# A change to a kernel

A Trainium2 kernel in raw Bass. Each change is traced through the code before it is run; then its result is given, and at the end why.

## The inputs

From the reference program:

~~~python
D_MODEL = 1024
BATCH = 1
SEQ = 2048
DEPTH = 1
DEC_BATCH = 8
DEC_SEQ = 4
PAST_LEN = 4096
PAGE_SIZE = 128
N_HEADS = 8
N_KV_HEADS = 2
HEAD_DIM = 64
GROUP = N_HEADS // N_KV_HEADS
ATTN_W = N_HEADS * HEAD_DIM
KV_W = N_KV_HEADS * HEAD_DIM
WINDOW = 128
LRU_W = D_MODEL // 2
LRU_BLOCKS = 8
LRU_BW = LRU_W // LRU_BLOCKS
CONV_W = 4
LRU_C = 8.0
MIX_W = ATTN_W + LRU_W
IN_W = ATTN_W + 2 * KV_W + 2 * LRU_W
Q_END = ATTN_W
K_END = Q_END + KV_W
V_END = K_END + KV_W
X_END = V_END + LRU_W
D_FF = -(-8 * D_MODEL // (3 * 256)) * 256
EPS = 1e-6
NEG = -1e30
kernel_name = "hymba_swa_sink_rglru_decoder_step"
_drawn_inputs = setup_inputs
def setup_inputs(seed: int = 0) -> dict:
    key = jax.random.key(seed)
    ks = jax.random.split(key, 23)
    def nrm(k, shape, scale):
        return jax.random.normal(k, shape, jnp.float32) * scale
    u = jax.random.uniform(ks[16], (DEPTH, LRU_W), jnp.float32, minval=0.9, maxval=0.999)
    return {
        'x_prompt': nrm(ks[0], (BATCH, SEQ, D_MODEL), 1.0),
        'x_sample': nrm(ks[1], (DEC_BATCH, DEC_SEQ, D_MODEL), 1.0),
        'cache_k': nrm(ks[2], (DEPTH, DEC_BATCH, WINDOW, N_KV_HEADS, HEAD_DIM), 1.0),
        'cache_v': nrm(ks[3], (DEPTH, DEC_BATCH, WINDOW, N_KV_HEADS, HEAD_DIM), 1.0),
        'state_conv': nrm(ks[4], (DEPTH, DEC_BATCH, CONV_W - 1, LRU_W), 1.0),
        'state_h': nrm(ks[5], (DEPTH, DEC_BATCH, LRU_W), 0.5),
        'g_mix': 1.0 + nrm(ks[6], (DEPTH, D_MODEL), 0.02),
        'w_in': nrm(ks[7], (DEPTH, D_MODEL, IN_W), D_MODEL ** -0.5),
        'b_in': nrm(ks[8], (DEPTH, IN_W), 0.02),
        'attn_sinks': nrm(ks[9], (DEPTH, N_HEADS), 0.5),
        'conv_w': nrm(ks[10], (DEPTH, CONV_W, LRU_W), CONV_W ** -0.5),
        'conv_b': nrm(ks[11], (DEPTH, LRU_W), 0.02),
        'w_a': nrm(ks[12], (DEPTH, LRU_BLOCKS, LRU_BW, LRU_BW), LRU_BW ** -0.5),
        'b_a': nrm(ks[13], (DEPTH, LRU_W), 0.02),
        'w_i': nrm(ks[14], (DEPTH, LRU_BLOCKS, LRU_BW, LRU_BW), LRU_BW ** -0.5),
        'b_i': nrm(ks[15], (DEPTH, LRU_W), 0.02),
        'lam': jnp.log(u) - jnp.log1p(-u),
        'w_out': nrm(ks[17], (DEPTH, MIX_W, D_MODEL), MIX_W ** -0.5),
        'b_out': nrm(ks[18], (DEPTH, D_MODEL), 0.02),
        'g_ffn': 1.0 + nrm(ks[19], (DEPTH, D_MODEL), 0.02),
        'w_ffn_in': nrm(ks[20], (DEPTH, D_MODEL, 2 * D_FF), D_MODEL ** -0.5),
        'w_ffn_out': nrm(ks[21], (DEPTH, D_FF, D_MODEL), D_FF ** -0.5),
        'g_final': 1.0 + nrm(ks[22], (D_MODEL,), 0.02),
    }
def setup_inputs(seed=0):
    import zlib
    import numpy as np
    out = dict(_drawn_inputs(seed))
    spreads = {}
    factors = {'attn_sinks': 3.665,
     'b_a': 8.0,
     'b_i': 7.953,
     'b_out': 2.689,
     'g_ffn': 3.973,
     'g_final': 2.824}
    for name, (base, spread) in spreads.items():
        noise = np.random.default_rng([zlib.crc32(name.encode()), seed]).standard_normal(out[name].shape)
        drawn = base * np.exp(spread * noise) if base else spread * noise
        out[name] = __import__('jax').numpy.asarray(drawn.astype(out[name].dtype))
    for name, factor in factors.items():
        out[name] = (out[name] * factor).astype(out[name].dtype)
    return out
~~~

## The kernel

This version passes the check below. Parts that the changes do not touch are left out, as marked.

~~~python
import concourse.bass as bass
from concourse import mybir
from contextlib import ExitStack
F32 = mybir.dt.float32
F32R = mybir.dt.float32r
ALU = mybir.AluOpType
ACT = mybir.ActivationFunctionType
P = 128
WINDOW = 128
HEAD = 64
EPS = 1e-6
GELU_K = 0.7978845608028654
GELU_C = 0.044715
CONV_W = 4
# ... lines 15 to 22 left out
    def __init__(self, sem, per_block, step=1, primed=True):
        self.sem, self.per, self.step, self.primed = sem, per_block, step, primed
    def prime(self, eng):
        eng.sem_inc(self.sem, self.per * self.step)
    def wait(self, eng, b, k):
        eng.wait_ge(self.sem, (b * self.per + (self.per if self.primed else 0) + k) * self.step)
    def by(self, ins):
        ins.then_inc(self.sem, self.step)
class Chain:
    def __init__(self, eng, sem):
        self.eng, self.sem, self.n = eng, sem, 0
# ... lines 34 to 41 left out
def hymba_layer(nc, x_p, x_s, cache_k, cache_v, conv_in, h_in, units, vecs, w_a, w_i, sinks_p, sinks_s,
                g_fin, ident_in, dist_in, dist_s_in, per_row,
                y_p, y_s, nk_p, nv_p, nc_p, nh_p, nk_s, nv_s, nc_s, nh_s, d_ff):
    SEQ, DM = x_p.shape[1], x_p.shape[2]
    DB, DT = x_s.shape[0], x_s.shape[1]
    NS = DB * DT
    T = 512
    NB = SEQ // T
    W = T + NS
    QB = T // WINDOW
    KT = DM // P
# ... lines 53 to 57 left out
    FCH = []
# ... lines 59 to 63 left out
    UH = 2 + JT
# ... lines 65 to 67 left out
    UO0 = UH + 2 * LC
    U_O = [UH + 2 * LC + m for m in range(KT)]
    U_IN, U_OUT, at = [], [], UH + 2 * LC + KT
# ... lines 71 to 74 left out
    NU = at
# ... lines 76 to 89 left out
    with ctx:
        ctx.enter_context(nc.allow_non_contiguous_dma("small state vectors"))
        top = [-(-nc.sbuf_base // 64) * 64]
        def place(name, shape, dt=F32, at=None):
            size = 4
            for s in shape[1:]:
                size *= s
            size = -(-size // 64) * 64
            where = top[0] if at is None else at[0]
            t = nc.alloc_sbuf_tensor_at(name, list(shape), dt, offset=where)
            if at is None:
                top[0] += size
            else:
                at[0] += size
            return t
        raw_at = [top[0]]
# ... lines 106 to 108 left out
        w_lo = place("w_lo", [P, RING, KT * P], F32R)
        xT = place("xT", [P, KT, W])
        h_at = [top[0]]
        hT = place("hT", [P, KT, W])
# ... lines 113 to 119 stand in the diff
        kT = place("kT", [P, WINDOW + W])
        vT_s = place("vT_s", [P, NS])
        v_tok = place("v_tok", [P, 1 + QB, P])
        ident = place("ident", [P, P])
        ones = place("ones", [P, P])
        dist = place("dist", [P, 2 * WINDOW])
        b_at = [top[0]]
        dist_b = place("dist_b", [P, 2 * WINDOW])
        mixs = place("mixs", [P, KT, NS], at=b_at)
        sinks = place("sinks", [P, NH])
        gates_w = place("gates_w", [P, 2, LC, P])
        gfin = place("gfin", [P, DM])
        vec = place("vec", [P, vecs.shape[1]])
        rows = place("rows", [P, 4])
        sink_s = place("sink_s", [P, NKV])
        lru_c = place("lru_c", [P, 4, LC])
# ... lines 136 to 141 stand in the diff
        ssum = place("ssum", [P, W])
        rinv = place("rinv", [P, W])
        mx = place("mx", [P, 2, NH // 2])
        nm = place("nm", [P, 2, NH // 2])
# ... lines 146 to 149 left out
        std_t = place("std_t", [P, QB + 1])
        rstd_t = place("rstd_t", [P, QB + 1])
# ... lines 152 to 157 left out
        xs_b = place("xs_b", [P, LC, (CONV_W - 1) * DB + NS])
        ys_b = place("ys_b", [P, LC, NS])
        HH = NH // 2
        hs0 = place("hs0", [P, LC, DB])
        r = top[0]
        x_at = [r]
        x_tok = place("x_tok", [P, QB, DM])
# ... lines 165 to 167 left out
        top[0] = max(top[0], a2[0])
# ... lines 169 to 177 left out
        sq = place("sq", [P, 2, W], at=a3)
        x_n = (th, gt, a32[:, 0], a32[:, 1])
        top[0] = max(top[0], a3[0])
# ... lines 181 to 187 left out
        y_tok = place("y_tok", [P, 2, DM], at=a2)
        ssum_y = place("ssum_y", [P, W], at=a2)
        top[0] = max(top[0], a2[0])
# ... lines 191 to 220 left out
        bank = [ctx.enter_context(nc.psum_tensor(f"bank{i}", [P, 512], F32)) for i in range(8)]
        G = bank[0:3]
        S = bank[3:5]
        TB = bank[5:7]
        V = bank[7]
        def sem(name):
            return ctx.enter_context(nc.semaphore(name))
# ... lines 228 to 233 left out
        gemm_done = Signal(sem("gemm_done"), NU)
        gemm_half = sem("gemm_half")
        read_in = Signal(sem("read_in"), UO0)
        read_in_half = sem("read_in_half")
        freed = Signal(sem("freed"), NU - UO0)
        freed_half = sem("freed_half")
# ... lines 240 to 249 left out
        sqy_ready = Signal(sem("sqy_ready"), KT)
        sqy_added = Signal(sem("sqy_added"), KT)
        stath_done = Signal(sem("stath_done"), 1)
        staty_done = Signal(sem("staty_done"), 1)
# ... lines 254 to 262 left out
        stdy_ready = Signal(sem("stdy_ready"), 1)
# ... lines 264 to 290 left out
        gate_tanh = Signal(sem("gate_tanh"), NF)
        act_f = Signal(sem("act_f"), NF)
        act_hi = Signal(sem("act_hi"), NF)
# ... lines 294 to 299 stand in the diff
        zeroed = sem("zeroed")
        setup_act = sem("setup_act")
        setup_done = sem("setup_done")
# ... lines 303 to 306 left out
        state_out = sem("state_out")
        ys_out = sem("ys_out")
        smp_pe = sem("smp_pe")
        smp_act = sem("smp_act")
        smp_dve = sem("smp_dve")
# ... lines 312 to 328 left out
        N_STATE_OUT = CONV_W - 1 + 3
# ... lines 330 to 338 left out
        def units_read(eng, b, k):
            if 0 < k <= UO0:
                read_in.wait(eng, b, k)
            else:
                freed.wait(eng, b, k - UO0 if k > 0 else k)
# ... lines 344 to 350 left out
        def splits_before(b, u):
            b, u = b + u // NU, u % NU
            return u if b == 0 else NU + (b - 1) * (NU - KEEP) + max(0, u - KEEP)
        def raw_landed(b, u):
            b, u = b + u // NU, u % NU
# ... lines 356 to 358 left out
            rest = [k for k in range(KEEP, NU) if k % RAW == i]
            return 16 * (sum(transfers[i::RAW]) + (b - 1) * len(rest) + sum(k <= u for k in rest))
        def slot(b, u):
            b, u = b + u // NU, u % NU
# ... lines 363 to 371 left out
        assert KEEP % 4 == 2 and NU % RING == 0 and KEEP % RING == 1 and RAW_LAST % 4 == 1
        def stored(u):
            return 32 * (u // RING + 1)
# ... lines 375 to 380 stand in the diff
            def load_raw(b, u):
                n = splits_before(b, u)
                if n >= RAW:
                    sp.wait_ge(w_ready, n - RAW + 1)
                if b > 0 and KEEP <= u < KEEP + RAW:
                    gemm_done.wait(sp, b, RAW_LAST + 1)
                n = kt_of[u] * P
                raw, src, landed = w_raw[:, u % RAW, :], units[u], raw_in[u % RAW]
                if u not in U_O:
                    sp.dma_start(raw[:, 0:n], src[:, 0:n]).then_inc(landed, 16)
                    return
                sp.dma_start(raw[:, JT * P:n], src[:, JT * P:n]).then_inc(landed, 16)
                for g in range(NKV):
                    for c in range(2):
                        k = 2 * g + c
                        sp.dma_start(
                            raw[g * HEAD:(g + 1) * HEAD, 2 * c * P:2 * (c + 1) * P].rearrange("d (o m) -> d o m", o=2),
                            src[:, k * P:(k + 1) * P].rearrange("(o d) m -> d o m", o=2)).then_inc(landed, 16)
            def store_parts(u):
                sp.wait_ge(w_ready, u + 1)
                sp.dma_start(keep[u, 0], w_hi[:, u % RING, :].bitcast(F32)).then_inc(kept_out[u % RING], 16)
                sp.dma_start(keep[u, 1], w_lo[:, u % RING, :].bitcast(F32)).then_inc(kept_out[u % RING], 16)
            def load_parts(b, u):
                if u == 1:
                    sp.wait_ge(w_ready, splits_before(b, 0))
                elif u < 4:
                    gemm_done.wait(sp, b, (-2, None, -1, 0)[u])
                elif u == KEEP - 1:
                    gemm_done.wait(sp, b, u - 3 + 1)
                else:
                    gemm_done.wait(sp, b, u - 4 + 1)
                landed = kept_in[slot(b, u)]
                hi, lo = parts(b, u)
                sp.dma_start(hi.bitcast(F32), keep[u, 0]).then_inc(landed, 16)
                sp.dma_start(lo.bitcast(F32), keep[u, 1]).then_inc(landed, 16)
            for u in range(NU):
# ... lines 417 to 419 left out
            for u in range(KEEP - RING, KEEP):
                sp.wait_ge(kept_out[u % RING], stored(u))
            for b in range(1, NB):
                for u in range(KEEP):
# ... lines 424 to 429 stand in the diff
                for m in range(QB):
                    x_in.by(pool.dma_start(x_tok[:, m, :], x_p[0, bass.ds(b * T + m * P, P), :]))
            load_x(0)
            nc.gpsimd.memset(gates_w[:, :, :, :], 0.0).then_inc(zeroed, 1)
            nc.gpsimd.memset(ones[:, :], 1.0).then_inc(zeroed, 1)
            nc.gpsimd.memset(eps_t[:, :], EPS).then_inc(zeroed, 1)
# ... lines 436 to 439 left out
            for dst, src in ((dist[:, :], dist_in[0]), (dist_b[:, :], dist_in[1]), (sinks[:, :], sinks_p),
                             (gfin[:, :], g_fin), (rows[:, :], per_row), (sink_s[:, :], sinks_s)):
                pool.dma_start(dst, src).then_inc(const_in, 16)
            pool.wait_ge(zeroed, 1)
            for n, w in enumerate((w_a, w_i)):
# ... lines 445 to 448 left out
            for o, c in ((nk_s, cache_k), (nv_s, cache_v)):
                pool.dma_start(o[0, :, 0:WINDOW - DT].rearrange("b s g d -> b (s g d)"),
                               c[0, :, DT:WINDOW].rearrange("b s g d -> b (s g d)")).then_inc(cache_out, 16)
            for b in range(NB - 1):
                amix_ready.wait(pool, b, QB)
                xT_done.wait(pool, b, KT)
                if b == 0:
# ... lines 456 to 462 left out
                    pool.wait_ge(smp_dve, SMP_DVE_L)
                    for t in range(DT):
                        r0 = t * DB
                        pool.dma_start(nk_s[0, :, WINDOW - DT + t].rearrange("b g d -> b (g d)"),
                                       ks_out[r0:r0 + DB, :]).then_inc(kv_out, 16)
                        pool.dma_start(nv_s[0, :, WINDOW - DT + t].rearrange("b g d -> b (g d)"),
                                       vs_tok[r0:r0 + DB, :]).then_inc(kv_out, 16)
                    pool.wait_ge(smp_dve, SMP_DVE_OUT)
                    r0 = 0
                    for t in range(CONV_W - 1):
                        pool.dma_start(nc_s[0, :, t], outr[r0:r0 + DB, :]).then_inc(state_out, 16)
                        r0 += DB
                    pool.dma_start(nh_s[0], outr[r0:r0 + DB, :]).then_inc(state_out, 16)
                    pool.wait_ge(kv_out, 16 * 2 * DT)
                load_x(b + 1)
            b = NB - 1
            pool.wait_ge(smp_dve, SMP_DVE_K)
            v_ready.wait(pool, b, 1)
            pool.dma_start(nv_p[0, 0].rearrange("s g d -> s (g d)"), v_tok[:, QB, :]).then_inc(kv_out, 16)
            pool.dma_start(nk_p[0, 0].rearrange("s g d -> s (g d)"), k_out[:, :]).then_inc(kv_out, 16)
# ... lines 483 to 491 stand in the diff
                o.wait(pool, b, QB // 2)
        @block.tensor
        def _(pe):
            for s in (gemm_done, xT_done, stath_done, alongx_done, alongh_done, staty_done, vT_done, sc_done, pT_done,
                      av_done, recs_done,
                      gates_done, yT_done):
                s.prime(pe)
            smp = [0]
            def smp_by(ins):
                smp[0] += 1
                ins.then_inc(smp_pe, 1)
            def gemm(b, wide, u, hi, lo, tile_ready=None, kts=None, only=None, begins=0):
                kts = kts or list(range(kt_of[u]))
                first = kts[0] == begins
                final = kts[-1] == kt_of[u] - 1
                if is_kept(b, u):
                    pe.wait_ge(kept_in[slot(b, u)], loaded(b, u))
                else:
                    pe.wait_ge(w_ready, splits_before(b, u) + 1)
                w_h, w_l = parts(b, u)
                for c, (c0, c1) in enumerate(chunks(wide)):
                    if only is not None and c != only:
                        continue
                    j = JOB[b, u, c]
                    if first and j >= 3:
                        pb, pu, pc = JOBS[j - 3]
                        if wide_at(pb, pu) and pc == 0:
                            pe.wait_ge(read_in_half if pu < UO0 else freed_half, pu + 1 if pu < UO0 else pu - UO0 + 1)
                        else:
                            units_read(pe, pb, pu + 1)
                    out = G[j % 3][:, 0:c1 - c0]
                    for kt in kts:
                        if tile_ready and (c == 0 or only == c):
                            tile_ready(kt)
                        h = w_h[:, kt * P:(kt + 1) * P]
                        l = w_l[:, kt * P:(kt + 1) * P]
                        nc.tensor.matmul(out, h, hi[:, kt, c0:c1], start=(first and kt == kts[0]), stop=False)
                        nc.tensor.matmul(out, h, lo[:, kt, c0:c1], start=False, stop=False)
                        mm = nc.tensor.matmul(out, l, hi[:, kt, c0:c1], start=False, stop=(kt == kt_of[u] - 1))
                    if wide and c == 0 and final:
# ... lines 532 to 543 stand in the diff
                    mm = nc.tensor.matmul(TB[0][:, m * P:(m + 1) * P], rstd[:, m:m + 1].to_broadcast([P, P]),
                                          ident[:, :], start=True, stop=True)
                if wide:
                    mm = nc.tensor.matmul(TB[1][:, 0:NS], rstd[0:NS, QB:QB + 1].to_broadcast([NS, P]),
                                          ident[0:NS, 0:NS], start=True, stop=True)
                return mm
            xbank = [S[0], S[1], TB[0], TB[1]]
            def x_T(n, kt):
# ... lines 552 to 555 left out
                for m in range(QB):
                    mm = nc.tensor.transpose(xbank[kt % 4][:, m * P:(m + 1) * P],
                                             x_tok[:, m, kt * P:(kt + 1) * P], ident[:, :])
                xT_done.by(mm)
            def values_T(n):
                read_in.wait(pe, n, U_V + 1)
                for m in range(QB):
                    mm = nc.tensor.transpose(TB[0][:, m * P:(m + 1) * P], vT[:, m * P:(m + 1) * P], ident[:, :])
                if n == NB - 1:
                    mm = nc.tensor.transpose(TB[1][:, 0:P], kT[:, T:T + WINDOW], ident[:, :])
                vT_done.by(mm)
# ... lines 567 to 572 stand in the diff
                        y_ready.wait(pe, b, m - 1)
                    o = (S, TB)[m % 2]
                for kt in range(KT):
                    mm = nc.tensor.transpose(o[kt // 4][:, kt % 4 * P:(kt % 4 + 1) * P],
                                             hT[:, kt, m * P:(m + 1) * P], ident[:, :])
                yT_done.by(mm)
            def head(n, wide, b=None):
                ready = lambda kt: xlo_ready.wait(pe, n, kt + 1)
                gemm(n, wide, U_K, x_hi, x_lo, ready)
                gemm(n, wide, U_V, x_hi, x_lo)
                if b is not None:
                    y_stat(b, False)
                for j, u in enumerate(U_Q):
                    if b is not None:
                        y_T(b, j)
                    gemm(n, wide, u, x_hi, x_lo)
                if b is not None:
                    y_ready.wait(pe, b, QB)
                values_T(n)
            def mixers(b, last):
                def scores(s):
                    qb, jp = s // 2, s % 2
                    if s == 0:
                        read_in.wait(pe, b, U_Q[1] + 1)
                        y_ready.wait(pe, b, 0)
# ... lines 598 to 682 left out
                if last:
                    pe.wait_ge(smp_dve, SMP_DVE_MIX)
# ... lines 685 to 714 left out
            def sample_scores():
                pe.wait_ge(smp_dve, SMP_DVE_Q)
# ... lines 717 to 726 left out
            def sample_probs():
                pe.wait_ge(smp_dve, SMP_DVE_P)
# ... lines 729 to 732 left out
            def sample_attend():
                pe.wait_ge(smp_dve, SMP_DVE_PT)
                for bb in range(DB):
                    for g in range(NKV):
                        d = slice(g * HEAD, (g + 1) * HEAD)
                        rr = slice(bb * DT * JT, (bb + 1) * DT * JT)
                        nc.tensor.matmul(TB[g][d, rr], vc_tok[:, bb, d], pcT[:, g, rr],
                                         start=(bb == 0), stop=(bb == DB - 1), skip_group_check=True)
                for g in range(NKV):
                    d = slice(g * HEAD, (g + 1) * HEAD)
                    mm = nc.tensor.matmul(TB[g][d, 0:P], vs_tok[:, d], pnT[:, g, :], start=False, stop=True,
                                          skip_group_check=True)
                smp_by(mm)
            def sample_gates():
                pe.wait_ge(smp_dve, SMP_DVE_XC)
                for n in range(2):
                    for c in range(LC):
                        mm = nc.tensor.matmul(S[n][:, c * NS:(c + 1) * NS], gates_w[:, n, c, :], xc_s[:, c, :],
                                              start=True, stop=True)
                smp_by(mm)
            def sample_states():
                pe.wait_ge(smp_dve, SMP_DVE_OUTC)
                for c in range(LC):
                    mm = nc.tensor.transpose(TB[1][0:DT * DB, c * P:(c + 1) * P], outc[:, c, :], ident[:, :])
                smp_by(mm)
            def last_states():
                rinvh_ready.wait(pe, NB - 1, 1)
                pe.wait_ge(smp_dve, SMP_DVE_OUTQ)
# ... lines 761 to 766 stand in the diff
                if f == 0:
                    rinvh_ready.wait(pe, b, 1)
                if f < len(X_AT):
# ... lines 770 to 777 left out
            def ffn(b, last):
                f0 = 0
                for ci, nf in enumerate(FCH):
                    for f, (ug, uu) in enumerate(U_IN[ci]):
                        first = ci == 0 and f == 0
                        gemm(b, last, ug, x_hi, x_lo,
                             (lambda kt: hlo_ready.wait(pe, b, kt + 1)) if first else None, None,
                             0 if first else None)
                        if first:
                            sqh_added.wait(pe, b, KT)
                            amix_ready.wait(pe, b, QB)
                            if last:
                                pe.wait_ge(smp_dve, SMP_DVE_OUT)
                            stath_done.by(row_sums(ssum, last))
                            if last:
                                gemm(b, last, ug, x_hi, x_lo, None, None, 1)
                            gemm(b, last, uu, x_hi, x_lo, None, None, 0)
                            rstdh_ready.wait(pe, b, 1)
                            alongh_done.by(along(rstd_h, last))
                            if last:
                                gemm(b, last, uu, x_hi, x_lo, None, None, 1)
                        else:
                            gemm(b, last, uu, x_hi, x_lo)
                        if ci == len(FCH) - 1 and not last:
                            next_rows(b, f)
                        if b == 0 and f0 + f in sample_at:
                            sample_at[f0 + f]()
# ... lines 805 to 812 stand in the diff
            for kt in range(KT):
                mm = nc.tensor.transpose(V[:, kt * NS:(kt + 1) * NS], xs_tok[:, kt * P:(kt + 1) * P],
                                         ident[0:NS, 0:NS])
            smp_by(mm)
# ... lines 817 to 823 left out
            for b in range(NB - 1):
                mixers(b, False)
                ffn(b, False)
# ... lines 827 to 844 stand in the diff
                      rinvx_ready, rinvh_ready,
                      stdh_ready, stdy_ready, p_ready, pTa_ready, recs_read, amix_hi,
                      gates_read, lru_exp, gelu_th, lru_sqrt, lmix_hi, gate_tanh, act_hi, *y_out):
# ... lines 848 to 850 left out
            def smp_by(ins):
                smp[0] += 1
                ins.then_inc(smp_act, 1)
            A = nc.scalar.activation
            for dst, src in ((ident[:, :], ident_in), (vec[:, :], vecs)):
                act.dma_start(dst, src).then_inc(first_in, 16)
            for t in range(DT):
                act.dma_start(xs_tok[t * DB:(t + 1) * DB, :], x_s[:, t, :]).then_inc(xs_in, 16)
            def split(b, u, end=False):
                if end and u >= NU or is_kept(b, u):
# ... lines 861 to 865 left out
                n = kt_of[u % NU] * P
                A(w_hi[:, slot(b, u), 0:n], w_raw[:, u % RAW, 0:n], ACT.Copy).then_inc(w_hi_ready, 1)
            def deviations(dst, wide, ready):
# ... lines 869 to 885 left out
            def x_tile(n, kt):
                xT_done.wait(act, n, kt + 1)
                xT_moved.by(A(xT[:, kt, 0:T], xbank[kt % 4][:, :], ACT.Copy))
            def x_stat(n, wide):
                x_in.wait(act, n, QB)
                for m in range(QB):
                    chain.link(A(y_tok[:, 1, :], x_tok[:, m, :], ACT.Square, accum_out=sum_x[:, m:m + 1]))
                if wide:
                    chain.link(A(y_tok[0:NS, 1, :], xs_tok[:, :], ACT.Square, accum_out=sum_x[0:NS, QB:QB + 1]))
                    A(std_x[0:NS, QB:QB + 1], sum_x[0:NS, QB:QB + 1], ACT.Sqrt, bias=eps_t[0:NS, 0:1], scale=1.0 / DM)
                stdx_ready.by(A(std_x[:, 0:QB], sum_x[:, 0:QB], ACT.Sqrt, bias=eps_t[:, 0:1], scale=1.0 / DM))
# ... lines 897 to 899 left out
            def x_normed(n, wide, kt):
                w = W if wide else T
                xn_ready.wait(act, n, kt + 1)
                xhi_ready.by(A(x_hi[:, kt, 0:w], x_n[kt % 4][:, 0:w], ACT.Copy))
            def h_tile(b, wide, m):
                w = W if wide else T
                units_read(act, b, U_O[m] + 1)
                sqh_added.wait(act, b, m)
                sqh_ready.by(A(sq[:, 0, 0:w], hT[:, m, 0:w], ACT.Square))
# ... lines 909 to 917 stand in the diff
            def y_store(b, m, src):
                y_ready.wait(act, b, m + 1)
                y_out[m % 2].by(act.dma_start(y_p[0, bass.ds(b * T + m * P, P), :], src))
            def head(n, wide, b=None):
                def value(src, c0, c1):
                    if c1 > T:
                        A(vT_s[:, :], src[:, T - c0:W - c0], ACT.Identity, bias=v(VB + U_V))
# ... lines 925 to 932 left out
                for j, u in enumerate(U_Q):
                    read_unit(n, wide, u, lambda src, c0, c1: A(
                        qT[:, j, c0:c1], src, ACT.Identity, bias=qb_t[:, j:j + 1], scale=v(VQS + j)))
                    split(n, u + RING)
                    if b is not None:
                        y_store(b, j, y_tok[:, j % 2, :])
            def mixers(b, last):
                for o in y_out:
# ... lines 941 to 1025 left out
            def sample_exps():
                act.wait_ge(smp_dve, SMP_DVE_S)
# ... lines 1028 to 1030 left out
            def sample_gates():
                act.wait_ge(smp_pe, 6)
# ... lines 1033 to 1037 left out
            def sample_decay():
                act.wait_ge(smp_act, 2)
                for c in range(LC):
                    A(l_s[3][:, c, :], l_s[0][:, c, :], ACT.Exp, bias=lru_c[:, 2, c:c + 1], scale=lru_c[:, 2, c:c + 1])
                    ins = A(l_s[2][:, c, :], l_s[0][:, c, :], ACT.Tanh, bias=lru_c[:, 3, c:c + 1],
                            scale=lru_c[:, 3, c:c + 1])
                smp_by(ins)
            def sample_gelu():
                act.wait_ge(smp_dve, SMP_DVE_GI)
                chain.link(A(l_s[4][:, :, :], l_s[4][:, :, :], ACT.Tanh))
            def sample_root():
                act.wait_ge(smp_dve, SMP_DVE_M)
# ... lines 1050 to 1059 left out
            def ffn(b, last):
                w = W if last else T
                f0 = 0
                for ci, nf in enumerate(FCH):
                    for f, (ug, uu) in enumerate(U_IN[ci]):
                        n = f0 + f
# ... lines 1066 to 1076 left out
                        units_read(act, b, ug + 1)
                        gate_tanh.by(A(th[:, 0:w], gt[:, 0:w], ACT.Tanh, scale=0.5))
                        split(b, uu + RING, last)
                        act_f.wait(act, b, n + 1)
                        act_hi.by(A(a_hi[:, f, 0:w], a32[:, n % 2, 0:w], ACT.Copy))
                        if b == 0:
                            for step in sample_at.get(n, ()):
# ... lines 1084 to 1089 stand in the diff
                            if not last:
                                if m == 0:
                                    unit_done(act, b, U_IN[-1][-1][1])
                                x_normed(b + 1, False, m)
                            y_tile(b, last, m)
                    f0 += nf
# ... lines 1096 to 1098 left out
            A(set_t[:, 1, :], set_t[:, 0, :], ACT.Exp, scale=-1.0).then_inc(setup_act, 1)
            act.wait_ge(setup_done, 3)
            act.wait_ge(smp_pe, 1)
            chain.link(A(xT[:, :, T:W], V[:, 0:KT * NS].rearrange("p (k n) -> p k n", k=KT), ACT.Copy))
# ... lines 1103 to 1111 left out
            for b in range(NB - 1):
                mixers(b, False)
                ffn(b, False)
                head(b + 1, False, b)
                chain.restart()
            b = NB - 1
# ... lines 1118 to 1125 stand in the diff
                      rstdx_ready, rstdh_ready, xn_ready, k_moved,
                      sc_read, pTb_ready,
                      rec_ready, atok_ready, amix_ready, xc_ready, lru_m, gelu_in, lmix_f, lmix_ready, act_f, act_ready,
                      y_ready):
# ... lines 1130 to 1132 left out
            xbank = [S[0], S[1], TB[0], TB[1]]
            TT = nc.vector.tensor_tensor
            TS = nc.vector.tensor_scalar
            STT = nc.vector.scalar_tensor_tensor
            smp = [0]
            def by(ins, want=None):
                smp[0] += 1
                ins.then_inc(smp_dve, 1)
                dve.wait_ge(smp_dve, smp[0])
                assert want is None or want == smp[0], (want, smp[0])
            def split(b, u, end=False):
                if end and u >= NU or is_kept(b, u):
                    return
                dve.wait_ge(w_hi_ready, splits_before(b, u) + 1)
                n = kt_of[u % NU] * P
                TT(w_lo[:, slot(b, u), 0:n], w_raw[:, u % RAW, 0:n], w_hi[:, slot(b, u), 0:n],
                   ALU.subtract).then_inc(w_ready, 1)
            def evacuate(b, wide, u, op):
                for c, (c0, c1) in enumerate(chunks(wide)):
                    done(dve, b, u, c, wide)
                    ins = op(G[JOB[b, u, c] % 3][:, 0:c1 - c0], c0, c1)
                    if c < len(chunks(wide)) - 1:
                        ins.then_inc(freed_half, 1)
# ... lines 1156 to 1158 left out
            def add_square(b, wide, kt, total, src, ready, added):
                w = W if wide else T
                ready.wait(dve, b, kt + 1)
# ... lines 1162 to 1188 left out
            def y_tile(b, wide, m):
                add_square(b, wide, m, ssum_y, sq[:, 0], sqy_ready, sqy_added)
# ... lines 1191 to 1195 left out
            def y_scale(b, m, o=None, dst=None):
                yT_done.wait(dve, b, m + 1)
                if dst is None:
                    y_out[m % 2].wait(dve, b, m // 2)
                    o, dst = (S, TB)[m % 2], y_tok[:, m % 2, :]
                for h in range(2):
                    ins = STT(out=dst[:, h * 512:(h + 1) * 512], in0=o[h][:, :],
                              scalar=rstd_t[:, m:m + 1], in1=gfin[:, h * 512:(h + 1) * 512],
                              op0=ALU.mult, op1=ALU.mult)
                y_ready.by(ins)
            def y_rstd(b, wide):
                stdy_ready.wait(dve, b, 1)
                if wide:
                    nc.vector.reciprocal(rstd_t[0:NS, QB:QB + 1], std_t[0:NS, QB:QB + 1])
                link(nc.vector.reciprocal(rstd_t[:, 0:QB], std_t[:, 0:QB]))
            def head(n, wide, b=None):
# ... lines 1212 to 1217 left out
                if n == 1:
                    dve.wait_ge(state_out, 16 * CONV_W)
# ... lines 1220 to 1357 left out
            def sample_load():
                dve.wait_ge(smp_pe, 2)
# ... lines 1360 to 1375 left out
            def sample_max():
                dve.wait_ge(smp_pe, 3)
# ... lines 1378 to 1391 left out
            def sample_probs():
                dve.wait_ge(smp_pe, 4)
# ... lines 1394 to 1396 left out
            def sample_attend():
                dve.wait_ge(smp_pe, 5)
# ... lines 1399 to 1424 left out
            def sample_gelu():
                link(TT(g_s[:, :, :], ys_b[:, :, :], ys_b[:, :, :], ALU.mult))
                link(TS(g_s[:, :, :], g_s[:, :, :], GELU_K * GELU_C, GELU_K, ALU.mult, ALU.add))
                by(TT(g_s[:, :, :], g_s[:, :, :], ys_b[:, :, :], ALU.mult), SMP_DVE_GI)
            def sample_lru():
                nc.vector.tensor_copy(outc[:, :, 0:(DT - 1) * DB], xs_b[:, :, D3 + DB:D3 + NS])
                dve.wait_ge(smp_act, 4)
                link(TT(i_s[:, :, :], i_s[:, :, :], m_s[:, :, :], ALU.mult))
                for k in range(DT):
# ... lines 1434 to 1437 left out
                by(nc.vector.tensor_copy(outc[:, :, (DT - 1) * DB:DT * DB], h_s[:, :, NS - DB:NS]), SMP_DVE_OUTC)
                link(STT(out=g_s[:, :, :], in0=g_s[:, :, :], scalar=1.0, in1=ys_b[:, :, :], op0=ALU.add,
                         op1=ALU.mult))
                by(STT(out=mixs[:, KT - LC:KT, :], in0=g_s[:, :, :], scalar=0.5, in1=h_s[:, :, :],
                       op0=ALU.mult, op1=ALU.mult), SMP_DVE_MIXF)
            def sample_states():
                dve.wait_ge(smp_pe, 7)
                by(nc.vector.tensor_copy(outr[:, :], TB[1][0:DT * DB, :]), SMP_DVE_OUT)
            sample_at = {1: (sample_load, sample_q), 2: (sample_max,), 3: (sample_norm,), 4: (sample_probs,),
                         5: (sample_attend, sample_conv, sample_gelu), 7: (sample_square,), 8: (sample_lru,),
                         9: (sample_states,)}
            def last_states():
# ... lines 1450 to 1455 stand in the diff
                for ci, nf in enumerate(FCH):
                    for f, (ug, uu) in enumerate(U_IN[ci]):
                        n = f0 + f
# ... lines 1459 to 1468 left out
                        link(STT(out=gt[:, 0:w], in0=th[:, 0:w], scalar=1.0, in1=gt[:, 0:w],
                                 op0=ALU.add, op1=ALU.mult))
                        evacuate(b, last, uu, scaled(lambda c0, c1: a32[:, n % 2, c0:c1]))
                        units_read(dve, b, uu + 1)
                        act_f.by(STT(out=a32[:, n % 2, 0:w], in0=gt[:, 0:w], scalar=0.5, in1=a32[:, n % 2, 0:w],
# ... lines 1474 to 1476 left out
                        act_ready.by(TT(a_lo[:, f, 0:w], a32[:, n % 2, 0:w], a_hi[:, f, 0:w], ALU.subtract))
# ... lines 1478 to 1482 left out
                        if ci == len(FCH) - 1 and not last:
                            next_rows(b, f)
                    for m, u in enumerate(U_OUT[ci]):
                        if ci == len(FCH) - 1 and not last:
                            x_normed(b + 1, False, m)
                        evacuate(b, last, u, lambda src, c0, c1: TT(hT[:, m, c0:c1], src, hT[:, m, c0:c1], ALU.add))
                        split(b, u + RING, last)
# ... lines 1490 to 1496 stand in the diff
            TT(qb_t[:, :], vec[:, VB + U_Q[0]:VB + UH], vec[:, VQS:VQS + JT], ALU.mult).then_inc(setup_done, 1)
            lam = vec[:, VLAM:VLAM + LC]
            link(TS(set_t[:, 5, :], lam, -1.0, None, ALU.mult))
# ... lines 1500 to 1502 left out
            link(TS(set_t[:, 2, :], e, 2.0, None, ALU.add))
            link(nc.vector.reciprocal(set_t[:, 2, :], set_t[:, 2, :]))
            link(TT(set_t[:, 2, :], set_t[:, 2, :], e, ALU.mult))
            link(TT(set_t[:, 3, :], set_t[:, 2, :], set_t[:, 2, :], ALU.mult))
            link(TS(set_t[:, 4, :], set_t[:, 3, :], 1.0 / 19, None, ALU.mult))
            for k in (17, 15, 13, 11, 9, 7, 5, 3):
                link(STT(out=set_t[:, 4, :], in0=set_t[:, 4, :], scalar=1.0 / k, in1=set_t[:, 3, :],
                         op0=ALU.add, op1=ALU.mult))
            link(STT(out=set_t[:, 4, :], in0=set_t[:, 4, :], scalar=1.0, in1=set_t[:, 2, :],
                     op0=ALU.add, op1=ALU.mult))
            link(TS(set_t[:, 4, :], set_t[:, 4, :], 8.0, None, ALU.mult))
            link(TS(set_t[:, 5, :], set_t[:, 5, :], 0.0, 4.0, ALU.max, ALU.mult))
            link(TT(lru_c[:, 3, :], set_t[:, 4, :], set_t[:, 5, :], ALU.add))
            TS(lru_c[:, 2, :], lru_c[:, 3, :], -1.0, None, ALU.mult)
            TS(lru_c[:, 0, :], vec[:, VBA:VBA + LC], 0.5, None, ALU.mult)
            TS(lru_c[:, 1, :], vec[:, VBI:VBI + LC], 0.5, None, ALU.mult).then_inc(setup_done, 1)
# ... lines 1519 to 1533 left out
            for b in range(NB - 1):
                mixers(b, False)
                ffn(b, False)
                head(b + 1, False, b)
                chain.restart()
# ... lines 1539 to 1557 stand in the diff
    import concourse.bacc as bacc
    from concourse.bass_utils import run_bass_kernel_spmd
    f = np.float32
    A = {k: np.asarray(v) for k, v in dict(
        x_prompt=x_prompt, x_sample=x_sample, cache_k=cache_k, cache_v=cache_v, state_conv=state_conv,
        state_h=state_h, w_a=w_a, w_i=w_i).items()}
    DM = A["x_prompt"].shape[2]
    SEQ = A["x_prompt"].shape[1]
    DB, DT = A["x_sample"].shape[:2]
    KT = DM // P
# ... lines 1568 to 1595 left out
    at = 0
# ... lines 1597 to 1649 left out
~~~

## The check

Each version is built for the chip and then run in the instruction-level simulator with its race detector on. The run must end, and the outputs must be finite and agree with the reference within bounds. A version can fail by a data race, a semaphore race, a deadlock, NaN or inf, wrong values, a read of memory that it has not written, or a refusal by the build. The simulator fills memory that was never written with NaN and refuses most reads of bytes that still belong to an earlier tile.

## Change 1, to the kernel above

~~~diff
--- before.py
+++ after.py
@@ -113,7 +113,7 @@
         h_end = top[0]
         a_hi = place("a_hi", [P, KT, W], F32R)
         a_lo = place("a_lo", [P, KT, W], F32R)
-        x_at = [top[0]]
+        yg = place("yg", [P, KT, W], at=[top[0]])
         x_hi = place("x_hi", [P, KT, W], F32R)
         x_lo = place("x_lo", [P, KT, W], F32R)
         qT = place("qT", [P, JT, W])
@@ -136,6 +136,7 @@
         set_t = place("set_t", [P, 6, LC])
         qb_t = place("qb_t", [P, JT])
         eps_t = place("eps_t", [P, 1])
+        gcol = place("gcol", [P, KT])
         x_prev = place("x_prev", [P, LC, CONV_W - 1])
         h_prev = place("h_prev", [P, LC])
         a_tok = place("a_tok", [P, NH * HEAD], at=[top[0]])
@@ -294,6 +295,12 @@
         act_ready = Signal(sem("act_ready"), NF)
         yT_done = Signal(sem("yT_done"), QB)
         y_ready = Signal(sem("y_ready"), QB)
+        gcol_done = sem("gcol_done")
+        gcol_ready = sem("gcol_ready")
+        yg_ready = sem("yg_ready")
+        end_rstd = sem("end_rstd")
+        end_act = sem("end_act")
+        end_dve = sem("end_dve")
         y_out = [Signal(sem(f"y_out{i}"), QB // 2, 16) for i in range(2)]
         first_in = sem("first_in")
         const_in = sem("const_in")
@@ -375,6 +382,9 @@
         def loaded(b, u):
             here = [(c, k) for c in range(1, b + 1) for k in range(KEEP) if (c, k) <= (b, u)]
             return 32 * sum(slot(c, k) == slot(b, u) for c, k in here)
+        END = (0, 1, 2, QB, 3)
+        END_BANKS = {0: S, 1: TB, 2: (G[0], G[1]), QB: (G[2], V), 3: S}
+        END_EARLY = KT - 2
         block = ctx.enter_context(nc.Block())
         @block.sync
         def _(sp):
@@ -424,6 +434,14 @@
                     load_parts(b, u)
                 for u in range(KEEP, NU):
                     load_raw(b, u)
+            for n, m in enumerate(END):
+                sp.wait_ge(end_act, n + 1)
+                sp.wait_ge(end_dve, n + 1)
+                if m < QB:
+                    y_out[m % 2].by(sp.dma_start(y_p[0, bass.ds((NB - 1) * T + m * P, P), :], x_tok[:, m, :]))
+                else:
+                    for t in range(DT):
+                        sp.dma_start(y_s[:, t, :], y_tok[t * DB:(t + 1) * DB, 0, :]).then_inc(ys_out, 16)
         @block.gpsimd
         def _(pool):
             def load_x(b):
@@ -483,9 +501,6 @@
             pool.wait_ge(smp_dve, SMP_DVE_OUTP)
             pool.dma_start(nc_p[0, 0], outr_p[0:CONV_W - 1, :]).then_inc(state_out, 16)
             pool.dma_start(nh_p[0], outr_p[CONV_W - 1:CONV_W, :]).then_inc(state_out, 16)
-            pool.wait_ge(smp_dve, SMP_DVE_Y)
-            for t in range(DT):
-                pool.dma_start(y_s[:, t, :], y_tok[t * DB:(t + 1) * DB, 0, :]).then_inc(ys_out, 16)
             for done_, n in ((cache_out, 2), (kv_out, N_KV_OUT), (state_out, N_STATE_OUT), (ys_out, DT)):
                 pool.wait_ge(done_, 16 * n)
             for o in y_out:
@@ -532,12 +547,15 @@
                         mm.then_inc(gemm_half, 1)
                 if final and only in (None, len(chunks(wide)) - 1):
                     gemm_done.by(mm)
-            def row_sums(total, wide):
+            def row_sums(total, wide, begin=True, end=True):
                 for m in range(QB):
                     mm = nc.tensor.matmul(V[:, m:m + 1], total[:, m * P:(m + 1) * P], ones[:, 0:1],
-                                          start=True, stop=True)
+                                          start=begin and (end or m == 0), stop=end,
+                                          skip_group_check=not (begin and end))
                 if wide:
-                    mm = nc.tensor.matmul(V[0:NS, QB:QB + 1], total[:, T:W], ones[:, 0:1], start=True, stop=True)
+                    mm = nc.tensor.matmul(V[0:NS, QB:QB + 1], total[:, T:W], ones[:, 0:1],
+                                          start=begin and end, stop=end,
+                                          skip_group_check=not (begin and end))
                 return mm
             def along(rstd, wide):
                 for m in range(QB):
@@ -567,6 +585,31 @@
             def y_stat(b, wide):
                 sqy_added.wait(pe, b, KT)
                 staty_done.by(row_sums(ssum_y, wide))
+            def end_T(m, kts):
+                pe.wait_ge(yg_ready, kts[-1] + 1)
+                o = END_BANKS[m]
+                for kt in kts:
+                    if m < QB:
+                        mm = nc.tensor.transpose(o[kt // 4][:, kt % 4 * P:(kt % 4 + 1) * P],
+                                                 yg[:, kt, m * P:(m + 1) * P], ident[:, :])
+                    else:
+                        mm = nc.tensor.transpose(o[kt // 4][0:NS, kt % 4 * P:(kt % 4 + 1) * P], yg[:, kt, T:W],
+                                                 ident[:, :])
+                return mm
+            def last_rows(b):
+                for m in (0, 1):
+                    end_T(m, list(range(END_EARLY, KT - 1)))
+                sqy_ready.wait(pe, b, KT)
+                staty_done.by(row_sums(sq[:, 0], True, False, True))
+                for m in (0, 1):
+                    yT_done.by(end_T(m, [KT - 1]))
+                freed.wait(pe, b, NU - UO0)
+                yT_done.by(end_T(2, list(range(KT))))
+                stdy_ready.wait(pe, b, 1)
+                smp_by(end_T(QB, list(range(KT))))
+                pe.wait_ge(end_act, 1)
+                pe.wait_ge(end_dve, 1)
+                yT_done.by(end_T(3, list(range(KT))))
             def y_T(b, m, o=None):
                 if o is None:
                     if m >= 2:
@@ -761,6 +804,10 @@
                 for c in range(LC):
                     mm = nc.tensor.transpose(TB[1][0:CONV_W, c * P:(c + 1) * P], outc_p[:, c, :], ident[:, :])
                 smp_by(mm)
+                for kt in range(KT):
+                    mm = nc.tensor.matmul(TB[0][:, kt:kt + 1], gfin[:, kt * P:(kt + 1) * P], ident[:, 0:1],
+                                          start=True, stop=True)
+                mm.then_inc(gcol_done, 1)
             sample_at = {1: sample_load, 2: sample_scores, 4: sample_probs, 5: sample_attend, 6: sample_gates,
                          9: sample_states}
             def next_rows(b, f):
@@ -805,8 +852,18 @@
                         if last and f0 + f == 1:
                             last_states()
                     for m, u in enumerate(U_OUT[ci]):
-                        gemm(b, last, u, a_hi, a_lo,
-                             (lambda kt, f0=f0: act_ready.wait(pe, b, f0 + kt + 1)) if m == 0 else None)
+                        end = last and ci == len(FCH) - 1
+                        ready = (lambda kt, f0=f0: act_ready.wait(pe, b, f0 + kt + 1)) if m == 0 else None
+                        if end and m == KT - 1:
+                            gemm(b, last, u, a_hi, a_lo, None, None, 0)
+                            sqy_added.wait(pe, b, KT - 1)
+                            row_sums(ssum_y, True, True, False)
+                            gemm(b, last, u, a_hi, a_lo, None, None, 1)
+                        else:
+                            gemm(b, last, u, a_hi, a_lo, ready)
+                        if end and m >= 2:
+                            end_T(0, [m - 2])
+                            end_T(1, [m - 2])
                     f0 += nf
             pe.wait_ge(first_in, 16 * N_FIRST)
             pe.wait_ge(xs_in, 16 * DT)
@@ -827,18 +884,7 @@
                 head(b + 1, False, b)
             mixers(NB - 1, True)
             ffn(NB - 1, True)
-            freed.wait(pe, NB - 1, NU - UO0)
-            y_T(NB - 1, 0)
-            y_stat(NB - 1, True)
-            y_T(NB - 1, 1)
-            y_T(NB - 1, 2, (G[0], G[1]))
-            stdy_ready.wait(pe, NB - 1, 1)
-            for kt in range(KT):
-                mm = nc.tensor.transpose((G[2], V)[kt // 4][0:NS, kt % 4 * P:(kt % 4 + 1) * P], hT[:, kt, T:W],
-                                         ident[:, :])
-            smp_by(mm)
-            y_ready.wait(pe, NB - 1, 1)
-            y_T(NB - 1, 3, S)
+            last_rows(NB - 1)
         @block.scalar
         def _(act):
             for s in (read_in, sqh_ready, sqy_ready, xhi_ready, xT_moved, hhi_ready, stdx_ready,
@@ -909,9 +955,20 @@
                 hhi_ready.by(A(x_hi[:, m, 0:w], hT[:, m, 0:w], ACT.Copy, scale=v(VG2 + m)))
             def y_tile(b, wide, m):
                 w = W if wide else T
+                if wide and m == KT - 1:
+                    sqy_added.wait(act, b, m)
+                    act.wait_ge(freed_half, U_OUT[-1][m] - UO0 + 1)
+                    A(sq[:, 0, 0:W // 2], hT[:, m, 0:W // 2], ACT.Square)
+                    A(yg[:, m, 0:W // 2], hT[:, m, 0:W // 2], ACT.Copy, scale=gcol[:, m:m + 1])
+                    units_read(act, b, U_OUT[-1][m] + 1)
+                    sqy_ready.by(A(sq[:, 0, W // 2:W], hT[:, m, W // 2:W], ACT.Square))
+                    A(yg[:, m, W // 2:W], hT[:, m, W // 2:W], ACT.Copy, scale=gcol[:, m:m + 1]).then_inc(yg_ready, 1)
+                    return
                 units_read(act, b, U_OUT[-1][m] + 1)
                 sqy_added.wait(act, b, m)
                 sqy_ready.by(A(sq[:, 0, 0:w], hT[:, m, 0:w], ACT.Square))
+                if wide:
+                    A(yg[:, m, :], hT[:, m, :], ACT.Copy, scale=gcol[:, m:m + 1]).then_inc(yg_ready, 1)
             def y_rms(b, wide):
                 staty_done.wait(act, b, 1)
                 deviations(std_t, wide, stdy_ready)
@@ -1084,6 +1141,9 @@
                                 step()
                         if ci == len(FCH) - 1 and not last:
                             next_rows(b, f)
+                    if last and ci == len(FCH) - 1:
+                        act.wait_ge(gcol_ready, 1)
+                        A(std_t[:, 0:1], eps_t[:, :], ACT.Sqrt)
                     for m, u in enumerate(U_OUT[ci]):
                         split(b, u + RING, last)
                         if ci == len(FCH) - 1:
@@ -1118,8 +1178,16 @@
             mixers(b, True)
             ffn(b, True)
             y_rms(b, True)
-            for m in range(QB):
-                y_store(b, m, x_tok[:, m, :])
+            act.wait_ge(end_rstd, 1)
+            for n, m in enumerate(END):
+                o = END_BANKS[m][0]
+                if m < QB:
+                    yT_done.wait(act, b, m + 1)
+                    A(x_tok[:, m, 0:512], o[:, :], ACT.Copy, scale=rstd_t[:, m:m + 1]).then_inc(end_act, 1)
+                else:
+                    act.wait_ge(state_out, 16 * N_STATE_OUT)
+                    act.wait_ge(smp_pe, 9)
+                    A(y_tok[0:NS, 0, 0:512], o[0:NS, :], ACT.Copy, scale=rstd_t[0:NS, m:m + 1]).then_inc(end_act, 1)
         @block.vector
         def _(dve):
             for s in (freed, sqh_added, sqy_added, xlo_ready, hlo_ready, v_ready,
@@ -1450,6 +1518,8 @@
                 dve.wait_ge(state_out, 16 * CONV_W)
                 dve.wait_ge(smp_pe, 8)
                 by(nc.vector.tensor_copy(outr_p[:, :], TB[1][0:CONV_W, :]), SMP_DVE_OUTP)
+                dve.wait_ge(gcol_done, 1)
+                nc.vector.tensor_copy(gcol[:, :], TB[0][:, 0:KT]).then_inc(gcol_ready, 1)
             def ffn(b, last):
                 w = W if last else T
                 f0 = 0
@@ -1490,7 +1560,8 @@
                         if ci == len(FCH) - 1:
                             if not last:
                                 x_rest(b + 1, False, m)
-                            y_tile(b, last, m)
+                            if not last or m < KT - 1:
+                                y_tile(b, last, m)
                     f0 += nf
             split(0, 0)
             dve.wait_ge(first_in, 16 * N_FIRST)
@@ -1539,19 +1610,22 @@
             b = NB - 1
             mixers(b, True)
             ffn(b, True)
-            y_rstd(b, True)
-            y_scale(b, 0, S, x_tok[:, 0, :])
+            stdy_ready.wait(dve, b, 1)
+            nc.vector.reciprocal(rstd_t[0:NS, QB:QB + 1], std_t[0:NS, QB:QB + 1])
+            nc.vector.reciprocal(rstd_t[:, 0:QB], std_t[:, 0:QB]).then_inc(end_rstd, 1)
+            dve.wait_ge(end_rstd, 1)
             dve.wait_ge(state_out, 16 * N_STATE_OUT)
-            dve.wait_ge(smp_pe, 9)
-            for h in range(2):
-                ins = STT(out=y_tok[0:NS, 0, h * 512:(h + 1) * 512], in0=(G[2], V)[h][0:NS, :],
-                          scalar=rstd_t[0:NS, QB:QB + 1], in1=gfin[0:NS, h * 512:(h + 1) * 512],
-                          op0=ALU.mult, op1=ALU.mult)
-            ins.then_inc(smp_dve, 1)
-            for m, o in ((1, TB), (2, (G[0], G[1])), (3, S)):
-                y_scale(b, m, o, x_tok[:, m, :])
+            for m in END:
+                o = END_BANKS[m][1]
+                if m < QB:
+                    yT_done.wait(dve, b, m + 1)
+                    TS(x_tok[:, m, 512:1024], o[:, :], rstd_t[:, m:m + 1], None, ALU.mult).then_inc(end_dve, 1)
+                else:
+                    dve.wait_ge(smp_pe, 9)
+                    TS(y_tok[0:NS, 0, 512:1024], o[0:NS, :], rstd_t[0:NS, m:m + 1], None,
+                       ALU.mult).then_inc(end_dve, 1)
 (SMP_DVE_L, SMP_DVE_Q, SMP_DVE_S, SMP_DVE_P, SMP_DVE_PT, SMP_DVE_AT, SMP_DVE_XC, SMP_DVE_GI, SMP_DVE_M, SMP_DVE_OUTC,
- SMP_DVE_MIXF, SMP_DVE_OUT, SMP_DVE_K, SMP_DVE_MIX, SMP_DVE_OUTQ, SMP_DVE_OUTP, SMP_DVE_Y) = range(1, 18)
+ SMP_DVE_MIXF, SMP_DVE_OUT, SMP_DVE_K, SMP_DVE_MIX, SMP_DVE_OUTQ, SMP_DVE_OUTP) = range(1, 17)
 def kernel(x_prompt, x_sample, cache_k, cache_v, state_conv, state_h, g_mix, w_in, b_in, attn_sinks, conv_w,
            conv_b, w_a, b_a, w_i, b_i, lam, w_out, b_out, g_ffn, w_ffn_in, w_ffn_out, g_final):
     import numpy as np
~~~

### Trace

1. The hunks in order.
- Placement: `x_at = [top[0]]` goes; `yg` [P, KT, W] F32 takes the offset of `x_hi`; `gcol` [P, KT] is new.
- Six new semaphores; `END`, `END_BANKS`, `END_EARLY` = KT-2 = 6.
- SP: last-block stores of y_p and y_s, gated by `end_act` and `end_dve`. Pool loses the y_s stores and the `SMP_DVE_Y` wait.
- PE: `row_sums` can be split in two; `end_T` and `last_rows` are new; `last_states` makes gcol in TB[0]; the last output unit is split by chunk; the old tail goes.
- ACT: `y_tile` writes `yg`, in halves for m = 7; a Sqrt into `std_t`; the tail scales half of each row tile.
- DVE: copies `gcol`, skips `y_tile` for m = 7, scales the other halves.

2. Placement. Is any live operand under `yg`? `yg` and `x_hi` both hold 8*544*4 = 17408 bytes per partition at one offset, and `x_lo` starts after them, so only `x_hi` is covered. Its last PE readers are the gate and up gemms of the last block. ACT's first `yg` write follows `units_read(act, b, U_OUT[-1][m] + 1)`, which needs DVE's evacuation of an output unit, which PE ran after all those gemms. `x_normed(b + 1...)` does not run in the last block. The alias is safe. `gcol` costs 64 bytes. `x_at` is assigned again by `x_at = [r]` before `x_tok`; whether a left-out line in between used the old one is not visible.

3. gcol arithmetic. `matmul(TB[0][:, kt:kt + 1], gfin[:, kt*P:(kt+1)*P], ident[:, 0:1])` is lhsT.T @ rhs, so row p receives gfin[0, kt*128+p]. That is the per-feature gain for tile kt, matching hT's partitions. The operands are SBUF F32 and the output is PSUM.

4. Is TB[0] free there? `last_states` begins with `rinvh_ready.wait(pe, NB - 1, 1)`, the same gate used in `next_rows` before it reuses the x banks, TB included. Afterwards DVE does `dve.wait_ge(gcol_done, 1)` and copies out. The next TB[0] write is `end_T(1, [0])` at m = 2, behind `yg_ready` >= 1; ACT raises that only after `act.wait_ge(gcol_ready, 1)`. DVE's TB[1] read for `outr_p` precedes that in `by`, which waits for it. Both banks are closed.

5. Does ACT read gcol before it exists? All `yg` copies come after that gcol_ready wait, at the head of the last U_OUT loop; PE and DVE reach `last_states` at f0+f == 1, earlier. There is no cycle. The warming Sqrt writes std_t[:, 0:1]; the later `deviations` waits on `staty_done`, which PE derives from later ACT signals, so the overwrite is ordered.

6. Output units on PE. m = 0 and 1: gemm only. m = 2: gemm, then `end_T(0,[0])` and `end_T(1,[0])` after yg_ready 1. m = 7: chunk 0, wait sqy_added 7, first sums, chunk 1, then kt = 5 at yg_ready 6. Can chunk 0 or 1 block for ever? By `JOBS[j - 3]`, u7 chunk 0 needs u5 chunk 1 freed, and u7 chunk 1 needs u6 chunk 0 freed. DVE adds square 6 in its m = 6 trip, before it waits for u7, and ACT's square 6 needs only unit 6 and sqy_added 6. PE proceeds.
The gemm_half increment occurs under `only=0`, and gemm_done under `only=1`, so each counts once.

7. ACT m = 7. It waits sqy_added 7, so DVE has consumed sq. The `freed_half` target is U_OUT[-1][7]-UO0+1; PE already uses the same numbering, `pu - UO0 + 1`. `evacuate` signals after chunk 0, covering columns 0 to 271 if the chunks meet at W//2; if the first chunk is longer it covers them too. The chunk function is left out. The second halves follow the full `units_read`. `sqy_ready` reaches 8 on the second Square and `yg_ready` 8 on the last Copy; the Trainium skill states ScalarE's queue is strict FIFO, and the signals sit on the last instructions of that queue.

8. Split sums in V. First pass: start is True only at m = 0. The Trainium skill's PSUM page says that clears written bits over the whole bank in the written quadrants, here all 128 partitions. Columns 1 to 3, and column QB with start False, then overwrite. Second pass: start False everywhere, so sq adds to its own column. Could another start in V intervene? Gemms use G and `end_T(0/1)` uses S and TB; V is written again only after `stdy_ready`. V's previous statistics were read before `rstdh_ready`, which PE waited for. DVE's skipped tile 7 is exactly what `sq[:, 0]` supplies, ordered by `sqy_ready.wait(pe, b, KT)`. Sums are complete.

9. Transposes. For m = 0 and 1, kts 0..5 in the loop, 6 from `range(6, 7)`, then 7: all eight, four 128-column blocks per bank. Later transposes clear bits, not data. m = 2 takes G[0], G[1] after all evacuations through `freed.wait(pe, b, NU - UO0)`. QB takes G[2] and V after stdy_ready, so ACT's statistics read is over. m = 3 reuses S after end_act 1 and end_dve 1, which are the reads of S[0] and S[1]. ACT and DVE always take different banks. The S banks' earlier readers belong to the mixers, whose results feed this ffn's gemms.

10. Tail counts. yT_done rises for m = 0, 1, 2, 3, matching m+1. smp_pe: 8 in `last_states`, then 9 from the QB transposes, as before. Both consumers walk END, so end_act and end_dve n+1 name the same tile for SP. ACT's wait for `end_rstd` and DVE's own wait cover both reciprocals. m = QB = 4 reads rstd_t column 4, of width QB+1.
Could the order of tiles deadlock? PE's m = 3 needs only the first consumer step. No.

11. Removed waits. The DVE `state_out` wait stays, and ACT gains one before writing y_tok. `SMP_DVE_Y` was the last value, so the other numbers hold. y_out still gets two 16-steps per parity, now from SP; the pool's final waits see 16*DT on ys_out and the full y_out. x_tok is written only after end_rstd, past every reader of the ffn scratch. PE's gfin load order rests on a const_in wait not printed.

12. Scaling. ACT Copy with a [P,1] scale already occurs in `h_tile`; DVE `TS` from PSUM with a pointer scalar is legal. Result h*g*rstd equals the old product.

13. Weighing. No fault follows from the printed lines. The riskiest new access is the early transposition into TB while gcol and state reads use those banks; ACT's gcol_ready wait ahead of every yg_ready closes it. The split accumulation in V is next, closed by the bit rule. The forecast is that the version passes, with the unseen chunk bounds and `x_at` uses as residual doubt.

Verdict before the run: it passes the check (chance of passing: 85 in 100).

### Result

The version passed the check. It also gave the right result on a Trainium2 chip.

## Why change 1 passed

A near version failed with a data race:

~~~text
RaceCondition: Single-core race (core 0)
WRITE(y_tok_117) without proper synchronization with prior op READ(outr_p_121) that updates state_out to 80, but this WRITE only waited on state_out >= 64. The prior op is SDMA packets on SWDGE queue 0 (qPoolDynamic) engines 0,1,2 (#49 on engine 0).
Prior Instruction I-1128 :  PL DMACopy wait:S[smp_dve]>=16 out=[dt.float32@out_nc_p_set:[[512, 3], [1, 512]]] in=[dt.float32@outr_p_121_set:[[512, 3], [1, 512]]] queue=qPoolDynamic mode=Copy oob_is_err=True cce_op=AluOpType.bypass single_packet=False ant_dge_precooked=False  update:S[state_out]+=16
[cut]
~~~

From that version to this one (the hunks that bear on the fault; 3 others are left out):

~~~diff
--- before.py
+++ after.py
@@ -1173,4 +1186,5 @@
                     A(x_tok[:, m, 0:512], o[:, :], ACT.Copy, scale=rstd_t[:, m:m + 1]).then_inc(end_act, 1)
                 else:
+                    act.wait_ge(state_out, 16 * N_STATE_OUT)
                     act.wait_ge(smp_pe, 9)
                     A(y_tok[0:NS, 0, 0:512], o[0:NS, :], ACT.Copy, scale=rstd_t[0:NS, m:m + 1]).then_inc(end_act, 1)
~~~

The easiest place to break is the sample tile in `y_tok`. Its bytes overlap `outr_p`, as the message shows, and Pool's stores of `nc_p` and `nh_p` still read `outr_p` late in the kernel.

`state_out` counts 16 per store: four sample stores give 64, `nc_p` gives 80, `nh_p` gives 96. `N_STATE_OUT` is `CONV_W - 1 + 3` = 6, so `16 * N_STATE_OUT` is 96.

In the kernel before the change only DVE wrote the sample row, behind `dve.wait_ge(state_out, 16 * N_STATE_OUT)`. Change 1 hands columns 0 to 511 to ACT. DVE's wait orders DVE, not ACT. In this version `act.wait_ge(state_out, 16 * N_STATE_OUT)` stands before that write.

The near version lacks it. Its message says a write of `y_tok_117` waited only for 64 and so is not ordered after the read of `outr_p_121` by I-1128 (`nc_p`, 64 to 80). The 64 is likely inherited from `dve.wait_ge(state_out, 16 * CONV_W)` in `head`. The message as printed does not name the writer; it is likely the ACT Copy, since DVE waits for 96.

The deciding rule comes from the code's counts and the message; the Trainium skill agrees that engines order only through semaphores.

The trace in hindsight. The forecast was right. Step 11 decided it: "ACT gains one before writing y_tok" names the line whose absence makes the near version fail. The step does not say that `outr_p` shares those bytes or count 64, 80, 96, and step 13 ranks TB and V as the risks, leaving `y_tok` out. Steps 2, 7 and 11 rested partly on left-out lines: uses of `x_at`, the chunk bounds, the `const_in` wait. The pass, and the right result on the chip, settle these doubts for this version as run.

To carry over. When a write is split between two engines, check that each engine is ordered after every outstanding reader of the aliased bytes, DMA stores included, by its own wait or by one it inherits from another engine, and recount the semaphore up to the last of those stores.
